# A change to a kernel

A Trainium2 kernel in Tile. Each change is traced through the code before it is run; then its result is given, and at the end why.

## The inputs

From the reference program:

~~~python
D_MODEL = 1024
BATCH = 1
SEQ = 512
DEPTH = 1
D_FF = 2816
A_WIDTH = 512
A_GROUPS = 8
A_GROUP_DIM = A_WIDTH // A_GROUPS
CHUNK = 128
B_HEADS = 8
B_QK_DIM = 64
B_V_DIM = 2 * B_QK_DIM
B_WIDTH = B_HEADS * B_V_DIM
ROPE_THETA = 500000.0
ROT_DIM = B_QK_DIM // 4
Q_BLOCK = 128
NORM_EPS = 1e-6
LN_EPS = 1e-5
COL_SIZES = (D_MODEL, D_MODEL, 2 * A_WIDTH,
             B_HEADS * 2 * B_QK_DIM, B_HEADS * 2 * B_QK_DIM, B_WIDTH)
IN_COLS = sum(COL_SIZES)
COL_SPLITS = tuple(int(c) for c in np.cumsum(COL_SIZES)[:-1])
_first_inputs = first_inputs
_narrow_inputs = first_inputs
D_SSM = 512
SSM_GROUP = 16
N_SSM_GROUPS = D_SSM // SSM_GROUP
SSM_STATE = 64
D_ATTN = D_MODEL - D_SSM
HEAD_DIM = 64
N_Q_HEADS = D_ATTN // HEAD_DIM
N_KV_HEADS = 2
Q_PER_KV = N_Q_HEADS // N_KV_HEADS
KV_DIM = N_KV_HEADS * HEAD_DIM
D_IN = D_SSM + D_ATTN + 2 * KV_DIM
WINDOW = 128
BLOCK = 128
N_BUCKETS = 32
MAX_DISTANCE = 128
CONV_WIDTH = 3
N_MOD = 6
EPS = 1e-6
NEG_INF = -1e30
def setup_inputs(seed=0):
    out = dict(first_inputs(seed))
    for name, value in second_inputs(seed + 1).items():
        if name != "x":
            out[name + "_2"] = value
    return out
def setup_inputs(seed=0):
    import zlib
    import numpy as np
    out = dict(_drawn_inputs(seed))
    spreads = {}
    factors = {'a_ln_gain': 4.415,
     'a_ln_bias': 4.485,
     'b_lambda_q1': 53.12,
     'norm1_w_2': 4.799,
     'lam_re_2': 64.0,
     'lam_im_2': 38.496,
     'log_dt_2': 45.56,
     'ssm_b_re_2': 48.976,
     'ssm_b_im_2': 52.64,
     'ssm_c_re_2': 53.52,
     'ssm_c_im_2': 51.296,
     'b_glu_2': 8.0,
     'q_norm_w_2': 8.0,
     'k_norm_w_2': 8.0,
     'sinks_2': 189.535,
     'out_norm_ssm_2': 6.604,
     'out_norm_attn_2': 6.439,
     'norm2_w_2': 4.353,
     'conv_b_2': 8.0}
    for name, (base, spread) in spreads.items():
        noise = np.random.default_rng([zlib.crc32(name.encode()), seed]).standard_normal(out[name].shape)
        drawn = base * np.exp(spread * noise) if base else spread * noise
        out[name] = jnp.asarray(drawn.astype(out[name].dtype))
    for name, factor in factors.items():
        out[name] = (out[name] * factor).astype(out[name].dtype)
    return out
~~~

## The kernel

This version passes the check below. Parts that the changes do not touch are left out, as marked.

~~~python
import math
from collections import deque
from contextlib import ExitStack
import numpy as np
import concourse.bass as bass
import concourse.tile as tile
from concourse import mybir
from concourse._compat import with_exitstack
from concourse.masks import make_identity
F32 = mybir.dt.float32
F32R = mybir.dt.float32r
I32 = mybir.dt.int32
AF = mybir.ActivationFunctionType
ALU = mybir.AluOpType
AX = mybir.AxisListType
PSUM = bass.MemoryType.PSUM
DRAM = bass.MemoryType.DRAM
P = 128
S = 512
D = 1024
DFF = 2816
NFF = DFF // P
EPS = 1e-6
LN_EPS = 1e-5
NEG = -1e30
PI_LO = 3.1415925
# ... lines 27 to 29 left out
MAGIC = 12582912.0
LAM_INIT = 0.8 - 0.6 * math.exp(-0.3 * 0)
NSLOT = 70
def t5_runs():
    n = np.arange(128)
    large = 16 + (np.log(np.maximum(n, 1) / 16) / math.log(128 / 16) * 16).astype(np.int32)
    bucket = np.where(n < 16, n, np.minimum(large, 31))
    runs, start = [], 0
    for i in range(1, 129):
        if i == 128 or bucket[i] != bucket[start]:
            runs.append((int(bucket[start]), start, i))
            start = i
    return runs
@with_exitstack
def hybrid_blocks_kernel(ctx: ExitStack, tc: tile.TileContext, A: dict, out: bass.AP, dbg=None):
    nc = tc.nc
    A = {k: (v[0] if v.shape[0] == 1 and len(v.shape) > 1 else v) for k, v in A.items()}
    out = out[0]
    ctx.enter_context(tc.manual_schedule())
    cp = ctx.enter_context(tc.tile_pool(name="consts", bufs=1))
    apool = ctx.enter_context(tc.tile_pool(name="acts", bufs=NSLOT))
    rp = ctx.enter_context(tc.tile_pool(name="raw", bufs=3))
    wp = ctx.enter_context(tc.tile_pool(name="split", bufs=3))
    sp = ctx.enter_context(tc.tile_pool(name="small", bufs=40))
    pp = ctx.enter_context(tc.tile_pool(name="psum", bufs=8, space=PSUM))
    dp = ctx.enter_context(tc.tile_pool(name="scratch", bufs=1, space=DRAM))
    V, SC, G, T = nc.vector, nc.scalar, nc.gpsimd, nc.tensor
    count = [0]
    def nm(s):
        count[0] += 1
        return f"{s}_{count[0]}"
    def slot(d=F32):
        n = nm("a")
        return apool.tile([P, 512], d, tag="a", name=n)
    def small(w=16):
        n = nm("s")
        return sp.tile([P, 16], F32, tag="s", name=n)[:, :w]
    def ps():
        n = nm("ps")
        return pp.tile([P, 512], F32, tag="mm", name=n)
    def const(shape, name, d=F32):
        return cp.tile(shape, d, tag=name, name=name)
    def dram(shape, name):
        return dp.tile(shape, F32, tag=name, name=name)
    def f32(t):
        return t.bitcast(F32)
    def dump(name, t):
        if dbg is not None and name in dbg:
            nc.sync.dma_start(dbg[name], t)
    class Stream:
        def __init__(s):
            s.raws, s.units = [], []
            s.left, s.tiles = [], {}
            s.nraw = s.nsplit = s.ntaken = s.live = 0
            s.ready = {}
            s.rest = deque()
        def raw(s, src, shape):
            s.raws.append((src, shape))
            s.left.append(0)
            return len(s.raws) - 1
        def unit(s, rid, view=None, fn=None, also=None):
            s.units.append((rid, view, fn, also))
            s.left[rid] += 1
        def pump(s, most=3):
            while s.nraw < len(s.raws) and s.live < most:
                src, (a, b) = s.raws[s.nraw]
                n = nm("raw")
                t = rp.tile([P, 2048], F32, tag="raw", name=n)
# ... lines 98 to 106 left out
        def split(s):
# ... lines 108 to 115 left out
            else:
# ... lines 117 to 119 left out
                hi = wp.tile([P, 1024], F32R, tag="hi", name=n + "h")
                lo = wp.tile([P, 1024], F32R, tag="lo", name=n + "l")
# ... lines 122 to 131 left out
                def rest():
                    for q, h, l in parts:
                        V.tensor_tensor(l, q, f32(h), ALU.subtract)
                    if also:
                        also(raw)
                    s.used(rid)
# ... lines 138 to 142 left out
        def used(s, rid):
            s.left[rid] -= 1
            if s.left[rid] == 0:
                s.live -= 1
                del s.tiles[rid]
            s.pump()
        def finish(s):
            while s.rest:
                s.rest.popleft()()
        def ahead(s, n=2):
            s.finish()
            while s.nsplit < len(s.units):
                have = sum(1 for i in range(s.ntaken, s.nsplit) if s.units[i][2] is None)
                if have >= n:
                    break
                s.split()
        def take(s, keep=2):
            while s.units[s.ntaken][2] is not None:
                if s.ntaken >= s.nsplit:
                    s.split()
                s.ntaken += 1
            if s.ntaken >= s.nsplit:
                s.split()
            s.finish()
            w = s.ready.pop(s.ntaken)
            s.ntaken += 1
            s.ahead(keep)
            return w
    ws = Stream()
    def kview(w, r0, nk, c0, nc_):
        return w[r0 : r0 + nk * P, c0 : c0 + nc_].rearrange("(k p) c -> p k c", p=P)
    def add_cols(w, c0, ncols, also=None):
        for c in range(c0, c0 + ncols, 256):
            r = ws.raw(kview(w, 0, 8, c, 256), (8, 256))
            for j in range(2):
                ws.unit(r, lambda t, j=j: t[:, :, j * P : (j + 1) * P],
                        also=also and not j and (lambda t, i=(c - c0) // 256: also(t, i)))
    def add_slab(w, c0, ncols=512, r0=0, nk=8, kpu=2, also=None):
        kpr = 2048 // ncols
        for k in range(0, nk, kpr):
            n = min(kpr, nk - k)
            r = ws.raw(kview(w, r0 + k * P, n, c0, ncols), (n, ncols))
            for j in range(0, n, kpu):
                ws.unit(r, lambda t, j=j: t[:, j : j + kpu, :], also=also and (lambda t, k=k, j=j: also(t[:, j : j + kpu], k + j)))
    def mixed_rows(w, c0, nc_):
        v = w[0:512, c0 : c0 + nc_].rearrange("(a j g h) c -> a g j h c", a=2, j=8, g=2)
        return [v[f // 2, f % 2] for f in range(4)]
    def add_half(w, r0, mixed=False, most=4):
        for c in range(0, 1024, 512):
            r = ws.raw(mixed_rows(w, c, 512) if mixed else kview(w, r0, 4, c, 512), (4, 512))
            for j in range(2):
                add = lambda r=r, j=j: ws.unit(r, lambda t: t[:, :, j * 256 : (j + 1) * 256])
                if most > c // 256 + j:
                    add()
        return add
    def add_glu(w):
        r = ws.raw(mixed_rows(w, 0, 512), (4, 512))
        for a in range(2):
            ws.unit(r, lambda t, a=a: [t[:, :, 256 * a : 256 * a + 256].rearrange("p k (j g h) -> p g k j h", j=8, g=2)[:, g] for g in range(2)])
# ... lines 202 to 220 left out
    def add_mod(it):
        cg, k = it
        r = ws.raw(A["w_mod_2"][k * P : (k + 1) * P, cg * 2048 : (cg + 1) * 2048].rearrange("p (a b) -> p a b", b=512), (4, 512))
        ws.unit(r, fn=lambda t, cg=cg, k=k: mod_step(t, cg, k))
    def add_down(w, fillers=()):
        fillers = deque(fillers)
        for r_ in range(2):
            for k in range(0, NFF, 4):
                n = min(4, NFF - k)
                r = ws.raw(kview(w, k * P, n, r_ * 512, 512), (n, 512))
                for j in range(0, n, 2):
                    ws.unit(r, lambda t, j=j: t[:, j : j + 2, :])
                if fillers:
                    add_mod(fillers.popleft())
        assert not fillers
# ... lines 236 to 259 left out
    def tick(n=1):
        ws.finish()
        for _ in range(n):
            while sides:
                try:
                    next(sides[0])
                    break
                except StopIteration:
                    sides.popleft()
    def drain():
        while sides:
            tick()
# ... lines 272 to 302 left out
        def columns():
            cols = const([P, n], name)
            p = ps()
            T.transpose(p[:, :n], rows[:n, :P], ident[:n, :n])
            V.tensor_copy(cols, p[:, :n])
            C.update({key: cols[:, at[key] : at[key] + r] for key, _, r, _ in specs})
        return columns
    def rows_of(name):
        a = A[name]
        if len(a.shape) == 1:
            return a.rearrange("(r p) -> r p", p=P)
        return a
    C = {}
    xin = {}
    def load_x(c, eng=nc.sync):
        for t in range(0, 4, 2):
            xin[c, t] = slot()
            eng.dma_start(xin[c, t].rearrange("p (t c) -> p t c", t=2),
                          A["x"][t * P : (t + 2) * P, c * 256 : c * 256 + 256].rearrange("(t p) c -> p t c", p=P))
# ... lines 322 to 329 left out
    def warm_up(n):
        for _ in range(n):
            T.transpose(idle[:, :P], ident, ident)
# ... lines 333 to 338 left out
    def mm(p, a, b, first, last):
        T.matmul(p, a, b, start=first, stop=last)
    def mmw(p, wh, wl, xh_, xl_, first, last):
        mm(p, wh, xh_, first, False)
        mm(p, wh, xl_, False, False)
        mm(p, wl, xh_, False, last)
    def mmx(p, xh_, xl_, wh, wl, first, last):
        mm(p, xh_, wh, first, False)
        mm(p, xh_, wl, False, False)
        mm(p, xl_, wh, False, last)
    waiting = deque()
    def later(fn):
        waiting.append(fn)
        while len(waiting) > 1:
            waiting.popleft()()
    def flush():
        while waiting:
            waiting.popleft()()
    def sumsq(m, src, scale=1.0, before=None, eng=None):
        q = slot()
        if m == 0:
            st["acc"] = q
        acc = st["acc"]
        SC.activation(q, src, AF.Square, scale=scale)
        def rest():
            if before is not None:
                before()
            if m:
                (eng or V).tensor_tensor(acc, acc, q, ALU.add)
        later(rest)
    def new_x(m, gain, src, to, scale=1.0, eng=None):
        h, l = slot(F32R), slot(F32R)
        SC.activation(h, src, AF.Copy, scale=gain)
        to[0][m], to[1][m] = h, l
        sumsq(m, src, scale, lambda: V.scalar_tensor_tensor(l, src, gain, f32(h), ALU.mult, ALU.subtract), eng)
    def split_act(src, eng=V):
        h, l = slot(F32R), slot(F32R)
        SC.activation(h, src, AF.Copy)
        eng.tensor_tensor(l, src, f32(h), ALU.subtract)
        return h, l
    def steps(*fns):
        def gen():
            for f in fns:
                f()
                yield
        sides.append(gen())
    def nop():
        pass
    def warm_sqrt():
        t = small(1)
        SC.activation(t, eps_t[:, 0:1], AF.Sqrt)
# ... lines 390 to 403 left out
    def norm_rows(rc):
        q, r = ps(), slot()
        for t in range(4):
            T.transpose(q[:, t * P : (t + 1) * P], rc[:, t : t + 1].broadcast_to([P, P]), ident)
        SC.copy(r, q)
        return r
    def rsqrt_small(dst, src, scale, which=0):
        SC.activation(dst, src, AF.Sqrt, bias=eps_t[:, which : which + 1], scale=scale)
        V.reciprocal(dst, dst)
    def interleaved(pa, pb, wa, wb, hook, after=False):
# ... lines 414 to 514 left out
        def __init__(s, hid):
            s.hid, s.parts = hid, {}
        def start(s):
            s.ahead(0, 0, 2)
        def ahead(s, rnd, k, n):
            for _ in range(n):
                if k >= NFF:
                    rnd, k = rnd + 1, 0
                if rnd < 2 and (rnd, k) not in s.parts:
                    s.parts[rnd, k] = split_act(s.hid[k])
                k += 1
# ... lines 526 to 553 left out
        def begin():
            if ticks > 1:
                yield
            st["rc"] = norm_begin()
            yield
        def gate_up(i, pg, pu):
            if i == 0:
                held.append((pg, pu))
                sides.appendleft(begin())
                return
            if i == 1:
                st["r"] = norm_rows(st["rc"])
            held.append((pg, pu))
            while held:
                gate_up_1(*held.pop(0))
        def gate_up_1(pg, pu):
            r = st["r"]
            g, u = slot(), slot()
            V.tensor_tensor(g, pg, r, ALU.mult)
            SC.activation(g, g, AF.Silu)
            V.tensor_tensor(u, pu, r, ALU.mult)
            V.tensor_tensor(u, u, g, ALU.mult)
            hid.append(u)
        down = Down(hid)
        pair_layer(NFF, gate_up, ticks, down.start, mid=mid)
        def done(rnd, t, p):
            m = 4 * rnd + t
            if m == 4:
                warm_sqrt()
            n = slot()
            V.scalar_tensor_tensor(n, p, 0.5, x[m], ALU.mult, ALU.add)
            x[m] = n
            if True:
                new_x(m, C[next_gain][:, m : m + 1], n, (xh, xl))
            if m == 7:
                flush()
        down_layer(down, False, done)
    def reduce_angle(a, tmp):
        V.tensor_scalar(tmp, a, 1.0 / (2 * math.pi), MAGIC, ALU.mult, ALU.add)
        V.tensor_scalar(tmp, tmp, MAGIC, None, ALU.subtract)
        for c in (TWO_PI_1, TWO_PI_2, TWO_PI_3):
            V.scalar_tensor_tensor(a, tmp, -c, a, ALU.mult, ALU.add)
        V.tensor_scalar(a, a, PI_LO, -PI_LO, ALU.min, ALU.max)
    def sin_cos(sin, cos, a):
        SC.activation(sin, a, AF.Sin)
        SC.activation(cos, a, AF.Abs)
        SC.activation(cos, cos, AF.Sin, scale=-1.0, bias=halfpi)
    E = {}
# ... lines 602 to 749 left out
    def cmul(dr, di, ar, ai, br, bi, t, e=V):
        e.tensor_tensor(dr, ar, br, ALU.mult)
        e.tensor_tensor(t, ai, bi, ALU.mult)
        e.tensor_tensor(dr, dr, t, ALU.subtract)
        e.tensor_tensor(di, ar, bi, ALU.mult)
        e.tensor_tensor(t, ai, br, ALU.mult)
        e.tensor_tensor(di, di, t, ALU.add)
# ... lines 757 to 890 left out
                    def bc(a):
                        return a[:, jx].unsqueeze(2).broadcast_to([P, 16, 8])
                    def vc(a):
                        return a[:, jx].unsqueeze(1).broadcast_to([P, 16, 8])
# ... lines 895 to 904 left out
                def cc_(a):
                    return a[:, jx].unsqueeze(1).broadcast_to([P, 9, 16])
                def pc_(a):
                    return a[:, jx].unsqueeze(2).broadcast_to([P, 9, 16])
# ... lines 909 to 960 left out
    def mod_cols(cg, acc, c0):
        p, t = ps(), small(4)
        for i in range(4):
            T.transpose(p[:, i * P : (i + 1) * P], acc[c0 // 4][:, i * P : (i + 1) * P], ident)
        c = 16 * cg + c0
        V.tensor_reduce(t, p.rearrange("p (i k) -> p i k", k=P), AX.X, ALU.add)
        V.tensor_tensor(modT[:, c : c + 4], t, C["bm"][:, c : c + 4], ALU.add)
        if c == 36:
            E["scale2"] = mod_scale("scale2", 32, "norm2_w_2")
    def mod_scale(name, c, key):
        m = const([P, 8], name)
        V.tensor_scalar(m, modT[:, c : c + 8], 1.0, None, ALU.add)
        V.tensor_tensor(m, m, C[key], ALU.mult)
        return m
# ... lines 975 to 1011 left out
    def mod_rows(i):
        q = ps()
        mm(q, ones, E["g2raw"][i], True, True)
        E["g2"][i] = E["g2b"][i]
        V.tensor_tensor(E["g2"][i], q, E["g2b"][i], ALU.add)
    xp = {}
    def x_in(m):
        p = xp[m] = ps()
        for t in range(4):
            T.transpose(p[:, t * P : (t + 1) * P], xin[m // 2, t // 2 * 2][:, (t % 2) * 256 + (m % 2) * P : (t % 2) * 256 + (m % 2 + 1) * P], ident)
        gain = C["ffn1_norm"][:, m : m + 1]
        xh[m], xl[m] = slot(F32R), slot(F32R)
        SC.activation(xh[m], p, AF.Copy, scale=gain)
        V.scalar_tensor_tensor(xl[m], p, gain, f32(xh[m]), ALU.mult, ALU.subtract)
    def x_square(m):
        sumsq(m, xp[m], eng=G)
        x[m] = slot()
        V.tensor_copy(x[m], xp.pop(m))
        flush()
# ... lines 1031 to 1034 left out
        if 2 <= k < 6:
            x_in(k + 2)
        if k >= 2:
            x_square(k - 2)
        if k == 6:
            ws.ahead(1)
            ws.finish()
        if k == 7:
            x_square(6)
            x_square(7)
            next(sides[0])
    x_in(0)
    x_in(1)
    warm_up(10)
    ws.split()
    ws.finish()
    ws.split()
    sides.append(prep_cols())
    others = [g() for g in (prep_bias, prep_gmlp, prep_rope, prep_s5)]
    sides.extend(others)
    ffn("mix_norm", 2, beside_x)
    drain()
    uT = []
    held = []
    def done_u(i, p):
        held.append(p)
        if i == 0:
            return
        if i == 1:
            st["rc"] = norm_begin()
            return
        if i == 2:
            st["r"] = norm_rows(st["rc"])
        while held:
            u = slot()
            V.tensor_tensor(u, held.pop(0), st["r"], ALU.mult)
            SC.activation(u, u, AF.Gelu)
            uT.append(u)
    cols_layer(4, done_u, xh, xl)
    r, rc = st["r"], st["rc"]
    vt = []
    mv = const([P, 4, 2], "lnmv")
    def done_v(t, p):
        v = slot()
        SC.activation(v, p, AF.Gelu, scale=rc[:, t : t + 1])
        s = small(6)
        V.bn_stats(s, v)
        V.bn_aggr(mv[:, t], s)
        vt.append(v)
    slab_layer(done_v)
    yah, yal = [None] * 4, [None] * 4
    def gmlp_gen():
        rs = const([P, 4], "lnrs")
        rsqrt_small(rs, mv[:, :, 1], 1.0, 1)
        lng, lnb = E["ln"]
        for i, v in enumerate(vt):
            V.tensor_scalar(v, v, mv[:, i, 0:1], rs[:, i : i + 1], ALU.subtract, ALU.mult)
            V.tensor_tensor(v, v, lng, ALU.mult)
            V.tensor_tensor(v, v, lnb, ALU.add)
            yield
        yield
        for f in range(4):
            p = ps()
            for c in range(4):
                for g2 in range(2):
                    g = 2 * f + g2
                    mm(p[g2 * 64 : g2 * 64 + 64, c * P : (c + 1) * P], vt[c][:, g * 64 : g * 64 + 64],
                       E["wst"][g // 4][:, (g % 4) * P : (g % 4 + 1) * P], True, True)
            y = slot()
            V.tensor_tensor(y.rearrange("p (c t) -> p c t", t=P), p.rearrange("p (c t) -> p c t", t=P),
                            E["bs"][:, f].unsqueeze(1).broadcast_to([P, 4, P]), ALU.add)
            V.tensor_tensor(y, y, uT[f], ALU.mult)
            yah[f], yal[f] = split_act(y)
            yield
    sides.append(gmlp_gen())
    qT, kT, vh = [None] * 8, [None] * 8, [None] * 8
    def qk_slab(which, half):
        zs = []
        ssq = const([P, 4, 8], nm("qkss"))
        tcs, tss = E["rope" + which]
        def done(t, p):
            z, q = slot(), slot()
            SC.activation(z, p, AF.Copy, scale=rc[:, t : t + 1])
            SC.activation(q, z, AF.Square)
            later(lambda: V.tensor_reduce(ssq[:, t], q.rearrange("p (h d) -> p h d", d=64), AX.X, ALU.add))
            zs.append(z)
        def rope(t):
            z3 = zs[t].rearrange("p (h d) -> p h d", d=64)
            V.tensor_tensor(z3, z3, ssq[:, t].unsqueeze(2).broadcast_to([P, 8, 64]), ALU.mult)
            sc = slot()
            s3 = sc[:, 0:256].rearrange("p (a h d) -> p a h d", a=2, d=16)
            tcb = tcs[:, t].unsqueeze(1).broadcast_to([P, 8, 16])
            V.tensor_tensor(s3[:, 0], z3[:, :, 0:16], tcb, ALU.mult)
            V.tensor_tensor(s3[:, 1, :, 0:8], z3[:, :, 8:16], tss[:, t, 0:8].unsqueeze(1).broadcast_to([P, 8, 8]), ALU.mult)
            V.tensor_tensor(s3[:, 1, :, 8:16], z3[:, :, 0:8], tss[:, t, 8:16].unsqueeze(1).broadcast_to([P, 8, 8]), ALU.mult)
            V.tensor_tensor(z3[:, :, 0:16], s3[:, 0], s3[:, 1], ALU.add)
        def trans():
            dst = qT if which == "q" else kT
            col = E["gv"][:, 0:1] if which == "q" else E["gv"][:, 1:2]
            f = ssq.rearrange("p t h -> p (t h)")
            rsqrt_small(f, f, 1.0 / 64)
            yield
            for t in range(4):
                rope(t)
                if t % 2:
                    yield
            yield
            pt = [ps() for _ in range(4)]
            for t in range(4):
                for h in range(4):
                    T.transpose(pt[h][:, t * P : (t + 1) * P], zs[t][:, h * P : (h + 1) * P], ident)
                if t == 1:
                    yield
            for h in range(4):
                o = slot()
                SC.activation(o, pt[h], AF.Copy, scale=col)
                dst[4 * half + h] = o
                yield
        slab_layer(done, 2)
        flush()
        sides.append(trans())
    parts = {}
    def split_qk(h, i):
        parts.setdefault(h, []).append(split_act((qT, kT)[i][h], G))
    qk_slab("q", 0)
    qk_slab("q", 1)
    qk_slab("k", 0)
    qk_slab("k", 1)
    steps(lambda: split_qk(0, 0), lambda: split_qk(0, 1))
    for half in range(2):
        for h in range(4):
            vh[4 * half + h] = slot()
        def done(t, p, half=half):
            for h in range(4):
                o = vh[4 * half + h][:, t * P : (t + 1) * P]
                i = p[:, h * P : (h + 1) * P]
                if h % 2:
                    SC.activation(o, i, AF.Copy, scale=rc[:, t : t + 1])
                else:
                    V.tensor_scalar(o, i, rc[:, t : t + 1], None, ALU.mult)
        slab_layer(done, 2)
    drain()
    ybh, ybl = [None] * 8, [None] * 8
    def attn_gen():
        items = [(h, qb) for h in range(8) for qb in range(4)]
        o_t, o_ss = {}, {}
        soft, trs = {}, {}
        def scores(h, qb):
            n = (qb + 1) * P
            pr_ = [ps(), ps()]
            for m in range(2):
                rows = slice(m * 64, m * 64 + 64)
                mmx(pr_[m][:, :n], *(t[rows, qb * P : n] for t in parts[h][0]), *(t[rows, :n] for t in parts[h][1]), True, True)
            if qb == 3:
                del parts[h]
            e, s = [], small(10)
            for m in range(2):
                d = pr_[m][:, n - P : n]
                V.tensor_tensor(d, d, cmask, ALU.add)
                V.tensor_reduce(s[:, m : m + 1], pr_[m][:, :n], AX.X, ALU.max, negate=True)
                t = slot()
                SC.activation(t[:, :n], pr_[m][:, :n], AF.Exp, bias=s[:, m : m + 1], accum_out=s[:, 2 + m : 3 + m])
                e.append(t)
            V.reciprocal(s[:, 4:6], s[:, 2:4])
            V.scalar_tensor_tensor(s[:, 6:7], s[:, 5:6], E["neglam"], s[:, 2:3], ALU.mult, ALU.mult)
            V.scalar_tensor_tensor(e[0][:, :n], e[1][:, :n], s[:, 6:7], e[0][:, :n], ALU.mult, ALU.add)
            soft[h, qb] = (e[0], s)
        def transposes(h, qb):
            e, s = soft.pop((h, qb))
            n = (qb + 1) * P
            p = ps()
            for k in range(qb + 1):
                T.transpose(p[:, k * P : (k + 1) * P], e[:, k * P : (k + 1) * P], ident)
            a = slot()
            SC.copy(a[:, :n], p[:, :n])
            trs[h, qb] = (a, s)
        def values(h, qb):
            a, s = trs.pop((h, qb))
            if qb == 0:
                o_t[h] = slot()
                o_ss[h] = const([P, 4], nm("oss"))
            p = ps()
            for k in range(qb + 1):
                mm(p[:, :P], a[:, k * P : (k + 1) * P], vh[h][:, k * P : (k + 1) * P], k == 0, k == qb)
            o = o_t[h][:, qb * P : (qb + 1) * P]
            V.tensor_scalar(o, p[:, :P], s[:, 4:5], None, ALU.mult)
            SC.activation(a[:, :P], o, AF.Square, accum_out=o_ss[h][:, qb : qb + 1])
        def finish(h):
            V.reciprocal(o_ss[h], o_ss[h])
            o3 = o_t[h].rearrange("p (q d) -> p q d", d=P)
            V.tensor_tensor(o3, o3, o_ss[h].unsqueeze(2).broadcast_to([P, 4, P]), ALU.mult)
        def out_t(h):
            p = ps()
            for qb in range(4):
                T.transpose(p[:, qb * P : (qb + 1) * P], o_t[h][:, qb * P : (qb + 1) * P], ident)
            a, b = slot(F32R), slot(F32R)
            SC.activation(a, p, AF.Copy, scale=E["subln"])
            V.scalar_tensor_tensor(b, p, E["subln"], f32(a), ALU.mult, ALU.subtract)
            ybh[h], ybl[h] = a, b
        n = len(items)
        roots = {19: (0, 1, 2, 3), 31: (4, 5, 6), n + 3: (7,)}
        fin, outs = deque(), deque()
        for i in range(n + 4):
            if 0 <= i - 2 < n:
                transposes(*items[i - 2])
            if 0 <= i - 4:
                h, qb = items[i - 4]
                values(h, qb)
            if i < n:
                scores(*items[i])
            if i % 4 in (0, 2) and i < n - 4:
                split_qk(i // 4 + 1, (0, 2).index(i % 4))
            if i in roots:
                for j, h in enumerate(roots[i]):
                    SC.activation(o_ss[h], o_ss[h], AF.Sqrt, bias=eps_t[:, 0:1], scale=1.0 / P)
                    fin.append((i + 1 + j, h))
            if outs and outs[0][0] <= i:
                out_t(outs.popleft()[1])
            if fin and fin[0][0] <= i:
                finish(fin[0][1])
                outs.append((i + 2, fin.popleft()[1]))
            yield
        for _, h in fin:
            finish(h)
            outs.append((0, h))
        for _ in range(4):
            yield
            if len(outs) > 1:
                out_t(outs.popleft()[1])
        while outs:
            out_t(outs.popleft()[1])
            yield
    sides.append(attn_gen())
    ga, gb = [], []
    def gate(lst):
        def done(i, p):
            g = slot()
            V.tensor_tensor(g, p, r, ALU.mult)
            SC.activation(g, g, AF.Tanh, scale=0.5)
            lst.append(g)
        return done
    cols_layer(8, gate(ga), xh, xl, 2)
    def done_a(i, p):
        V.scalar_tensor_tensor(ga[i], ga[i], 1.0, p, ALU.add, ALU.mult)
    half_layer(4, yah, yal, done_a, 2)
    cols_layer(8, gate(gb), xh, xl, 2)
    mh, ml = [None] * 8, [None] * 8
    def done_b(i, p):
        V.scalar_tensor_tensor(gb[i], gb[i], 1.0, p, ALU.add, ALU.mult)
        V.tensor_tensor(gb[i], gb[i], ga[i], ALU.add)
        h, l = slot(F32R), slot(F32R)
        SC.activation(h, gb[i], AF.Copy)
        later(lambda: V.tensor_tensor(l, gb[i], f32(h), ALU.subtract))
        mh[i], ml[i] = h, l
        if i == 7:
            flush()
    cols_layer(8, done_b, ybh, ybl, mid=lambda k: tick() if k < 7 else drain())
    def done_o(i, p):
        if i == 4:
            warm_sqrt()
        n = slot()
        V.scalar_tensor_tensor(n, p, 0.5, x[i], ALU.mult, ALU.add)
        x[i] = n
        new_x(i, C["ffn2_norm"][:, i : i + 1], n, (xh, xl))
        if i == 7:
            flush()
    cols_layer(8, done_o, mh, ml)
    ffn("scale1", 1)
    drain()
    def modulated(m, r, scale, shift):
        if m == 0:
            st["h"] = ([], [])
        h = slot()
        V.tensor_tensor(h, x[m], r, ALU.mult)
        a, b, l = slot(F32R), slot(), slot(F32R)
        SC.activation(a, h, AF.Identity, scale=scale[:, m : m + 1], bias=shift[:, m : m + 1])
        if m % 2:
            V.tensor_scalar(b, h, scale[:, m : m + 1], shift[:, m : m + 1], ALU.mult, ALU.add)
        else:
            SC.activation(b, h, AF.Identity, scale=scale[:, m : m + 1], bias=shift[:, m : m + 1])
        later(lambda: V.tensor_tensor(l, b, f32(a), ALU.subtract))
        st["h"][0].append(a)
        st["h"][1].append(l)
    def use_modulated():
        flush()
        xh[:], xl[:] = st["h"]
    u_d = dram([32, 16, 8, 64], "u_d")
    s5 = {}
    def load_s5(key, src, n):
        three = len(src.shape) == 3
        s5[key] = []
        for i in range(n):
            t = slot()
            if three:
                nc.sync.dma_start(t.rearrange("p (a b) -> p a b", b=P), src[:, 4 * i : 4 * i + 4, :])
            else:
                nc.sync.dma_start(t, src[:, 512 * i : 512 * i + 512])
            s5[key].append(t)
    def slab256(done, by_k=False, mid=None):
        pt = [ps() for _ in range(4)]
        for u in range(2):
            w = ws.take()
            order = [(kk, t) for t in range(4) for kk in range(4)]
            if by_k and u == 0:
                order = [(kk, t) for kk in range(4) for t in range(4)]
            for i, (kk, t) in enumerate(order):
                k = 4 * u + kk
                mmx(pt[t][:, 0:256], xh[k][:, t * P : (t + 1) * P], xl[k][:, t * P : (t + 1) * P],
                    w[0][:, kk], w[1][:, kk], k == 0, k == 7)
                if u == 1 and kk == 3:
                    done(t, pt[t])
                if i % 4 == 3:
                    if mid is not None:
                        mid(u, i // 4)
                    tick()
    def heads_view(t, n):
        return t.rearrange("p (h d) -> p h d", d=64)[:, :n]
    v2 = slot()
    kss = const([P, 4, 2], "kss")
    kz = slot()
    kd = [slot(), slot()]
    k2 = [None, None]
    held_kv = []
    def done_kv(t, p):
        if t == 0:
            held_kv.append(p)
        else:
            done_kv_1(t, p)
    def done_kv_1(t, p):
        n, z, v = slot(), kz[:, t * P : (t + 1) * P], v2[:, t * P : (t + 1) * P]
        V.scalar_tensor_tensor(z, p[:, 0:P], st["rc"][:, t : t + 1], st["kv"][:, 0:P], ALU.mult, ALU.add)
        V.scalar_tensor_tensor(v, p[:, P:256], st["rc"][:, t : t + 1], st["kv"][:, P:256], ALU.mult, ALU.add)
        q = slot()
        SC.activation(q[:, 0:P], z, AF.Square)
        later(lambda: V.tensor_reduce(kss[:, t], heads_view(q, 2), AX.X, ALU.add))
    def shift_row(key, to):
        q = ps()
        mm(q[:, 0:256], ones, part[key][:, 0:256], True, True)
        SC.copy(to, q[:, 0:256])
    def mid_kv(u, i):
        if (u, i) == (0, 3):
            st["kv"] = slot()[:, 0:256]
            shift_row("kv", st["kv"])
        if (u, i) == (1, 0):
            st["rc"] = norm_begin()
            done_kv_1(0, *held_kv)
    slab256(done_kv, True, mid_kv)
    flush()
    load_s5("er", s5_e[0], 4)
    load_s5("ei", s5_e[1], 4)
    kf = kss.rearrange("p t h -> p (t h)")
    rsqrt_small(kf, kf, 1.0 / 64)
    for t in range(4):
        o = kd[t // 2][:, (t % 2) * 256 : (t % 2) * 256 + 256].rearrange("p (g r d) -> p g r d", g=2, r=2)
        for g in range(2):
            V.tensor_scalar(o[:, g], kz[:, t * P + g * 64 : t * P + g * 64 + 64].unsqueeze(1).broadcast_to([P, 2, 64]),
                            kss[:, t, g : g + 1], None, ALU.mult)
    qn = const([P, 1], "qn2")
    V.tensor_scalar(qn, C["q_norm_w_2"], 0.125, None, ALU.mult)
    def k_trans():
        for g in range(2):
            p = ps()
            for t in range(4):
                c = (t % 2) * 256 + g * P
                T.transpose(p[:, t * P : (t + 1) * P], kd[t // 2][:, c : c + P], ident)
            k2[g] = slot()
            SC.activation(k2[g], p, AF.Copy, scale=C["k_norm_w_2"])
    qs = slot()
    qss, qz, q2 = {}, {}, [None] * 4
    def q_half(half):
        qss[half] = const([P, 4, 4], f"qss{half}")
        qz[half] = [slot(), slot()]
        def done(t, p):
            z = qz[half][t // 2][:, (t % 2) * 256 : (t % 2) * 256 + 256]
            V.scalar_tensor_tensor(z, p[:, 0:256], st["rc"][:, t : t + 1], qs[:, 256 * half : 256 * half + 256], ALU.mult, ALU.add)
            q = slot()
            SC.activation(q[:, 0:256], z, AF.Square)
            later(lambda: V.tensor_reduce(qss[half][:, t], heads_view(q, 4), AX.X, ALU.add))
        def mid(u, i):
            if (u, i) == (0, 1) and half == 0:
                st["r"] = norm_rows(st["rc"])
            if (u, i) == (0, 3):
                shift_row(("q", half), qs[:, 256 * half : 256 * half + 256])
        slab256(done, False, mid)
        flush()
        f = qss[half].rearrange("p t h -> p (t h)")
        rsqrt_small(f, f, 1.0 / 64)
        for i in range(2):
            z3 = qz[half][i].rearrange("p (t h d) -> p (t h) d", t=2, d=64)
            V.tensor_tensor(z3, z3, f[:, 8 * i : 8 * i + 8].unsqueeze(2).broadcast_to([P, 8, 64]), ALU.mult)
    def q_trans(half):
        for j in range(2):
            p = ps()
            for t in range(4):
                c = (t % 2) * 256 + j * P
                T.transpose(p[:, t * P : (t + 1) * P], qz[half][t // 2][:, c : c + P], ident)
            o = slot()
            SC.activation(o, p, AF.Copy, scale=qn)
            q2[2 * half + j] = o
    Bt = []
    for i in range(4):
        b = slot()
        h0 = 4 * (i // 2) + i % 2
        for h in range(2):
            nc.sync.dma_start(b[:, 256 * h : 256 * h + 256],
                              bias_w.rearrange("h q i -> h (q i)")[h0 + 2 * h, 127 : 127 + P * 383].rearrange("(q i) -> q i", i=383)[:, 0:256])
        Bt.append(b)
# ... lines 1442 to 1447 left out
    def two(t, h0):
        return t[:, h0 : h0 + 3 : 2]
# ... lines 1450 to 1484 left out
    def pv2(n, i):
# ... lines 1486 to 1496 left out
        if i % 2 == 1:
# ... lines 1498 to 1501 left out
            if g == 1:
                SC.activation(a, y2[n], AF.Square, accum_out=yss[:, n : n + 1])
    items = [(n, 2 * half + i) for half in range(2) for n in range(4) for i in range(2)]
    def item(i):
        if i < len(items):
            sc2(*items[i])
        if 0 <= i - 2 < len(items):
            tr2(*items[i - 2])
        if i == len(items) + 1:
            warm_sqrt()
        if 0 <= i - 4 < len(items):
            pv2(*items[i - 4])
    m8t = [slot(), slot()]
    def m8_tables():
        for i in range(2):
            m3 = m8t[i].rearrange("p (j c) -> p j c", c=64)
            V.tensor_copy(m3, E["m8"][:, 8 * i : 8 * i + 8].unsqueeze(2).broadcast_to([P, 8, 64]))
            V.memset(m3[:, :, 0], 0.0)
    U, rot, sv, zs = [], {}, {}, {}
    def done_u2(i, p):
        u, a = slot(), slot()
        V.tensor_tensor(a, p, st["r"], ALU.mult)
        SC.activation(u.rearrange("p (s c) -> p c s", s=8), a.rearrange("p (c s) -> p c s", s=8), AF.Identity, bias=st["shifts"][:, i : i + 1])
        nc.scalar.dma_start(u_d.rearrange("g h s c -> (g h) (s c)")[i * P : (i + 1) * P], u)
        t = slot()
        nc.gpsimd.dma_start(t.rearrange("p (g c) -> p g c", c=64), u_d.rearrange("g h s c -> (h s) g c")[:, 8 * i : 8 * i + 8])
        U.append(t)
# ... lines 1529 to 1547 left out
    def s5_scan(half):
        a, b = rot[half]
        zr, zi = slot(), slot()
        V.tensor_tensor_scan(zr, m8t[half], a, 0.0, ALU.mult, ALU.add)
        V.tensor_tensor_scan(zi, m8t[half], b, 0.0, ALU.mult, ALU.add)
        rot[half] = (zr, zi)
# ... lines 1554 to 1557 left out
        def sh(v, lo):
            return v.rearrange("p (j c) -> p j c", c=64)[:, :, lo : lo + 63]
# ... lines 1560 to 1574 left out
                def th(t):
                    return t.rearrange("p (t h) -> p t h", t=8)
# ... lines 1577 to 1601 left out
    def z_split(half):
        for f in (2 * half, 2 * half + 1):
            zh[f], zl[f] = split_act(zT[f])
# ... lines 1605 to 1612 left out
    load_s5("sin", s5_tab[1], 2)
    acts = [lambda i=i: item(i) for i in range(len(items) + 4)]
    acts.insert(2, lambda: q_trans(1))
    def attn_norm(a, b):
        rsqrt_small(yss[:, a:b], yss[:, a:b], 1.0 / 512)
        for n in range(a, b):
            V.tensor_scalar(y2[n], y2[n], yss[:, n : n + 1], None, ALU.mult)
# ... lines 1620 to 1654 left out
    def done_o2(i, p):
        n = slot()
        V.scalar_tensor_tensor(n, p, modT[:, 16 + i : 17 + i], x[i], ALU.mult, ALU.add)
        x[i] = n
# ... lines 1659 to 1664 left out
    def done_g(i, p):
        t = slot()
        SC.activation(t, p, AF.Tanh, scale=0.5, bias=E["hb"][:, i : i + 1])
        V.scalar_tensor_tensor(t, t, 1.0, zT[i], ALU.add, ALU.mult)
        new_x(i, E["hg"][:, i : i + 1], t, (ym_h, ym_l), 0.5)
        if i == 3:
            flush()
# ... lines 1672 to 1689 left out
    def mid_o3(k):
        if k == 1:
            st["rc"] = norm_begin(512, True)
        if k == 3:
            st["rs"] = norm_rows(st["rc"])
    half_layer(4, ym_h[:4], ym_l[:4], done_o3, mid=mid_o3)
    xt = {}
    def x_tokens(cg, t):
        p = ps()
        for m in range(4):
            T.transpose(p[:, m * P : (m + 1) * P], x[4 * cg + m][:, t * P : (t + 1) * P], ident)
        xt[cg, t] = slot()
        SC.copy(xt[cg, t], p)
    hid = [None] * NFF
    def done_up(i, pval, pgate):
        col = {w: (C[w][:, i : i + 1], C[w][:, i + NFF : i + NFF + 1]) for w in ("w0", "w1", "w2", "cb")}
        v, g = slot(), slot()
        SC.activation(g, pgate, AF.Identity, scale=col["w2"][1], bias=col["cb"][1])
        SC.activation(v, pval, AF.Identity, scale=col["w2"][0], bias=col["cb"][0])
        V.scalar_tensor_tensor(g[:, 1:], pgate[:, :511], col["w1"][1], g[:, 1:], ALU.mult, ALU.add)
        V.scalar_tensor_tensor(g[:, 2:], pgate[:, :510], col["w0"][1], g[:, 2:], ALU.mult, ALU.add)
        SC.activation(g, g, AF.Silu)
        V.scalar_tensor_tensor(v[:, 1:], pval[:, :511], col["w1"][0], v[:, 1:], ALU.mult, ALU.add)
        V.scalar_tensor_tensor(v[:, 2:], pval[:, :510], col["w0"][0], v[:, 2:], ALU.mult, ALU.add)
        V.tensor_tensor(v, v, g, ALU.mult)
        hid[i] = v
    def woven_pair(hook):
        wa, wb = ws.take(1), ws.take(1)
        pa, pb = ps(), ps()
        interleaved(pa, pb, wa, wb, hook, True)
        return [pa, pb]
    def beside_first(k):
        if k == 4:
            st["rc"] = norm_begin(soon=True)
        if k == 5:
            ws.finish()
        if k == 6:
            st["r"] = norm_rows(st["rc"])
    def beside_second(k):
        if k == 1:
            ws.ahead(1)
        modulated(k, st["r"], E["scale2"], modT[:, 24:32])
        if k == 6:
            pc = ps()
            for i in range(4):
                mm(pc[:, i : i + 1], part["up", i % 2][:, i // 2 * P : i // 2 * P + P], ones[:, 0:1], True, True)
            st["shifts"] = const([P, 4], "shifts2")
            V.tensor_copy(st["shifts"], pc[:, 0:4])
    pairs = [woven_pair(beside_first), woven_pair(beside_second)]
    use_modulated()
    def scaled(i):
        for j, p in enumerate(pairs[i]):
            t = slot()
            V.tensor_tensor(t, p, st["r"], ALU.mult)
            SC.activation(t, t, AF.Identity, bias=st["shifts"][:, 2 * i + j : 2 * i + j + 1])
            pairs[i][j] = t
# ... lines 1746 to 1750 left out
    def done_d(rnd, t, p):
        o = slot()
        V.tensor_tensor(o, p, E["g2"][rnd], ALU.mult)
        V.tensor_tensor(o, o, xt[rnd, t], ALU.add)
        nc.sync.dma_start(out[t * P : (t + 1) * P, rnd * 512 : rnd * 512 + 512], o)
    down_layer(down, True, done_d)
_INS = ['x', 'positions', 'ffn1_norm', 'ffn1_w_gate', 'ffn1_w_up', 'ffn1_w_down', 'mix_norm', 'w_in', 'a_ln_gain',
# ... lines 1758 to 1763 left out
_OUTS = [((1, 512, 1024), 'float32')]
def kernel(**inputs):
# ... lines 1766 to 1772 left out
    for name in _INS:
        a = _np.ascontiguousarray(inputs[name])
        arrays[f"in_{name}_dram"] = a
        args[name] = nc.dram_tensor(f"in_{name}_dram", a.shape, _mybir.dt.from_np(a.dtype), kind="ExternalInput").ap()
    outs = []
    for i, (shape, dtype) in enumerate(_OUTS):
        dt = _mybir.dt.from_np(_np.dtype(dtype))
        outs.append(nc.dram_tensor(f"out_{i}_dram", shape, dt, kind="ExternalOutput").ap())
# ... lines 1781 to 1786 left out
~~~

## The check

Each version is built for the chip and then run in the instruction-level simulator with its race detector on. The run must end, and the outputs must be finite and agree with the reference within bounds. A version can fail by a data race, a semaphore race, a deadlock, NaN or inf, wrong values, a read of memory that it has not written, or a refusal by the build. The simulator fills memory that was never written with NaN and refuses most reads of bytes that still belong to an earlier tile. Tile gives a tile its slot at its first write; tiles of one tag take their slots in the order in which the code first writes them, while other ready work may be reordered; a deadlock over slots is found when the kernel is built.

## Change 1, to the kernel above

~~~diff
--- before.py
+++ after.py
@@ -1232,13 +1232,13 @@
             V.scalar_tensor_tensor(b, p, E["subln"], f32(a), ALU.mult, ALU.subtract)
             ybh[h], ybl[h] = a, b
         n = len(items)
-        roots = {19: (0, 1, 2, 3), 31: (4, 5, 6), n + 3: (7,)}
+        roots = {20: (0, 1, 2, 3), 32: (4, 5, 6), n + 5 - 1: (7,)}
         fin, outs = deque(), deque()
-        for i in range(n + 4):
-            if 0 <= i - 2 < n:
-                transposes(*items[i - 2])
-            if 0 <= i - 4:
-                h, qb = items[i - 4]
+        for i in range(n + 5):
+            if 0 <= i - 3 < n:
+                transposes(*items[i - 3])
+            if 0 <= i - 5:
+                h, qb = items[i - 5]
                 values(h, qb)
             if i < n:
                 scores(*items[i])
~~~

### Trace

1. Hunk, in order.
- `roots` keys move 19→20, 31→32, n+3→n+4 (`n + 5 - 1`), which sets when the square roots of `o_ss` are issued.
- The loop goes from 36 trips to 37.
- `transposes` lags `scores` by 3 instead of 2, touching `soft`, one `ps()` bank and one slot of tag "a".
- `values` lags by 5 instead of 4, touching `trs`, `vh`, `o_t`, `o_ss` and one bank.
- No shape, pool or semaphore call changes.

2. Are the indices in range? n = 32.
- i = 0..2: only `scores` runs, since i-3 < 0.
- i = 3: `transposes(*items[0])` pops `soft[0,0]`, filled at i = 0.
- i = 5: `values(0,0)` pops `trs[0,0]`, filled at i = 3.
- i = 18: transposes item 15, values item 13, scores item 18.
- i = 34: the last transpose, item 31, filled at i = 31.
- i = 36: values item 31, filled at i = 34. The missing upper bound is closed by `range(n + 5)`, as 36-5 = 31. Every pop finds its key.

3. Does each square root follow all four columns of its `o_ss[h]`?
- Root 20: `values` has reached item 15, which is (3,3), so heads 0..3 are complete.
- Root 32: item 27 is (6,3), so heads 4..6 are complete.
- Root 36: item 31 is (7,3).
- `values` stands before `if i in roots` in the trip, so even the last `accum_out=o_ss[h][:, qb : qb + 1]` is traced before the Sqrt. No NaN from an unwritten column.

4. Are `fin` and `outs` still served?
- At 20: (21,0),(22,1),(23,2),(24,3). Finishes run at 21..24 and `out_t` at 23..26.
- At 32: (33,4),(34,5),(35,6). Finishes run at 33..35, with out 4 at 35 and out 5 at 36.
- At 36: (37,7) stays in `fin`. After the loop `for _, h in fin` finishes head 7, with `outs` holding 6 and 7. The four yields emit 6 and `while outs` emits 7.
- All eight heads get `ybh[h], ybl[h]`, exactly one trip later than before.

5. Can the delay leave `ybh` as None for the consumer? The generator now has one more yield. The final layer uses `mid=lambda k: tick() if k < 7 else drain()`, and `drain()` empties `sides`, so head 7 is complete by that point. Head 6 comes out three nexts before head 7, and heads 4 and 5 earlier still. How many ticks the gate layers give sits in `cols_layer` and `half_layer`, which are left out. A shift of one next fails only if the passing schedule had no slack; the printed lines do not show that.

6. Do the per-head operands survive? `split_qk(i // 4 + 1, ...)` and `del parts[h]` are keyed on the `scores` trip, unchanged. `vh[h]` is simply read one trip later, and nothing writes it again. `e[0]` is held by `soft` until its transposes. Tile adds the waits between DVE, PE and ACT.

7. PSUM: a trip still calls `ps()` once in `transposes`, once in `values`, twice in `scores`. Each of these tiles is read out by instructions in the same function, so none lives over the extra trip. Eight banks suffice as far as these functions go, and Tile keeps two live tiles off one bank, which covers the collision rule of the Trainium skill's PSUM page between different tiles.

8. Small pool: `s` lives from `scores` to `values`, now six at once in place of five, out of 40. `small(10)` fits the 16 wide tile.

9. Slots of tag "a": does one more held item exceed 70? During `scores(i)` there were two `e`, one in `soft`, two in `trs`: 5. Now `soft` holds i-1 and i-2: 6. The rest for head h:
- x, xh, xl: 24; `r`: 1; yah/yal: 8.
- vh plus `o_t`: about 9.
- q/k unsplit plus parts: 2(6-h)+8 = 20-2h.
- `ga`: if two ticks fall per column, about 2h+1, so these two total near 21.
The sum is about 63+6 = 69, against 70. The tick rate is an assumption, and any slots still held by the left-out preparation code are not counted. If the old peak were exactly 70, the build might find a slot deadlock.

10. Later, q/k run out while `ya` is released after `half_layer`; `yb` adds only one net slot per head, now one trip later. With `gb` 8, `ga` 8, `yb` 16, x 24 and `r`, about 57 remain. The tightest place is the first gate layer.

11. Forecast: the index arithmetic, root timing and tails are shifted consistently. The riskiest new demand is the extra `e[0]` slot, which the estimate places just under `NSLOT = 70`; hidden occupants leave deadlock as the main alternative. The riskiest new access, `soft.pop((h, qb))` three trips on, is closed by `soft[h, qb] = (e[0], s)`. A pass is the likelier outcome.

Verdict before the run: it passes the check (chance of passing: 64 in 100).

### Result

The version passed the check.

## Why change 1 passed

A near version read memory that it had not written, or went out of bounds:

~~~text
RuntimeError: Attempt to read data for sbuf tensor oss_1051_6470 (id: 927) accessed memory that's partially uninitialized
~~~

From that version to this one:

~~~diff
--- before.py
+++ after.py
@@ -1233,5 +1233,5 @@
             ybh[h], ybl[h] = a, b
         n = len(items)
-        roots = {20: (0, 1, 2, 3), 31: (4, 5, 6), n + 5 - 1: (7,)}
+        roots = {20: (0, 1, 2, 3), 32: (4, 5, 6), n + 5 - 1: (7,)}
         fin, outs = deque(), deque()
         for i in range(n + 5):
~~~

The change makes `values` run five trips behind `scores`, so every key of `roots` had to move with it. The tightest place is `roots = {20: (0, 1, 2, 3), 32: (4, 5, 6), n + 5 - 1: (7,)}`. With `h, qb = items[i - 5]`, trip 20 handles item 15, which is (3,3), trip 32 item 27, which is (6,3), and trip 36 item 31, which is (7,3). Each root falls in the very trip that writes its last column, and `values(h, qb)` stands above `if i in roots`, so all four columns written by `accum_out=o_ss[h][:, qb : qb + 1]` precede the Sqrt in code order. Tile then orders the read after those writes.

The near version differs in one key, 31 for 32. At trip 31 `values` has reached item 26, (6,2), so column 3 of head 6 is unwritten when `SC.activation(o_ss[h], o_ss[h], AF.Sqrt, ...)` reads the whole tile. The message names an `oss` tile as partially uninitialized. That it is head 6 is likely, since heads 4 and 5 are complete by then. The deciding rule, that most reads of unwritten bytes are refused, comes from the check and the message; the trip arithmetic comes from the code.

On a chip. No chip run of this version is shown, and a pass in the simulator leaves that open.

The trace in hindsight. Step 3 decided it, with items 15, 27 and 31 recounted correctly. Step 2 is false in "only `scores` runs" for i = 0..2: `split_qk` also runs at 0 and 2, by `if i % 4 in (0, 2) and i < n - 4`. Step 8 is false in "six at once in place of five": `values` comes before `scores` in a trip, so in code order the count is five in place of four, which still fits 40. Step 5 rested on tick counts in left-out layers, and step 9 assumed two ticks per column and could not see other holders; its sum of 69 is otherwise an estimate. The pass settles that this build found no slot deadlock and that `ybh` was filled in time; the exact slot peak stays unknown.

To carry over. When a software-pipelined loop gains a trip of lag, recompute for each hard-coded trip number which item its producer has reached, and check that the producer stands earlier in that same trip. A whole-tile read such as this Sqrt needs every column's write before it.
